# A change to a kernel

A Trainium2 kernel in Tile. Each change is traced through the code before it is run; then its result is given, and at the end why.

## The inputs

From the reference program:

~~~python
D_MODEL = 2048
BATCH = 1
SEQ = 512
DEPTH = 2
N_META = 16
GRID_W = 64
EPS = 1e-5
N_EVEN = (DEPTH + 1) // 2
N_ODD = DEPTH // 2
SSD_HEAD_DIM = 64
SSD_WIDTH = D_MODEL
SSD_HEADS = SSD_WIDTH // SSD_HEAD_DIM
SSD_GROUPS = 8
SSD_STATE = 128
SSD_GN = SSD_GROUPS * SSD_STATE
SSD_CONV = 5
SSD_CONV_CH = SSD_WIDTH + 2 * SSD_GN
CHUNK = 128
CONV_WIDTH = D_MODEL
CONV_KERNEL = 31
IN_E_SIZES = (SSD_WIDTH,
              SSD_WIDTH,
              SSD_GN,
              SSD_GN,
              SSD_HEADS,
              SSD_HEADS,
              CONV_WIDTH,
              CONV_WIDTH,
              CONV_WIDTH)
IN_E = sum(IN_E_SIZES)
OUT_E = SSD_WIDTH + CONV_WIDTH
NA_HEAD_DIM = 64
NA_WIDTH = D_MODEL
NA_HEADS = NA_WIDTH // NA_HEAD_DIM
NA_KH = 8
NA_KW = 16
IN_O = 4 * NA_WIDTH
kernel_name = "hybrid_ssd_conformer_natten_encoder"
_drawn_inputs = setup_inputs
def setup_inputs(seed: int = 0) -> dict:
    key = jax.random.key(seed)
    ks = jax.random.split(key, 24)
    f32 = jnp.float32
    ne, no = N_EVEN, N_ODD
    def nrm(k, shape, scale):
        return jax.random.normal(k, shape, f32) * scale
    dt0 = jnp.exp(jax.random.uniform(ks[6], (ne, 2, SSD_HEADS), f32, math.log(1e-3), math.log(1e-1)))
    return {
        "x": nrm(ks[0], (BATCH, SEQ, D_MODEL), 1.0),
        "meta_tokens": nrm(ks[1], (N_META, D_MODEL), 1.0),
        "e_norm_g": 1.0 + nrm(ks[2], (ne, D_MODEL), 0.02),
        "e_w_in": nrm(ks[3], (ne, D_MODEL, IN_E), D_MODEL ** -0.5),
        "e_conv_w": nrm(ks[4], (ne, SSD_CONV, SSD_CONV_CH), SSD_CONV ** -0.5),
        "e_conv_b": nrm(ks[5], (ne, SSD_CONV_CH), 0.02),
        "e_dt_bias": dt0 + jnp.log(-jnp.expm1(-dt0)),
        "e_A_log": jnp.log(jax.random.uniform(ks[7], (ne, 2, SSD_HEADS), f32, 1.0, 16.0)),
        "e_D": 1.0 + nrm(ks[8], (ne, SSD_HEADS), 0.1),
        "e_ssd_norm_g": 1.0 + nrm(ks[9], (ne, SSD_WIDTH), 0.02),
        "e_dw_w": nrm(ks[10], (ne, CONV_KERNEL, CONV_WIDTH), CONV_KERNEL ** -0.5),
        "e_dw_b": nrm(ks[11], (ne, CONV_WIDTH), 0.02),
        "e_ln_g": 1.0 + nrm(ks[12], (ne, CONV_WIDTH), 0.02),
        "e_ln_b": nrm(ks[13], (ne, CONV_WIDTH), 0.02),
        "e_w_out": nrm(ks[14], (ne, OUT_E, D_MODEL), OUT_E ** -0.5),
        "o_norm_g": 1.0 + nrm(ks[15], (no, D_MODEL), 0.02),
        "o_w_in": nrm(ks[16], (no, D_MODEL, IN_O), D_MODEL ** -0.5),
        "o_rpb": nrm(ks[17], (no, NA_HEADS, 2 * NA_KH - 1, 2 * NA_KW - 1), 0.1),
        "o_w_out": nrm(ks[18], (no, NA_WIDTH, D_MODEL), NA_WIDTH ** -0.5),
        "final_norm_g": 1.0 + nrm(ks[19], (D_MODEL,), 0.02),
    }
def setup_inputs(seed=0):
    import zlib
    import numpy as np
    out = dict(_drawn_inputs(seed))
    spreads = {}
    factors = {'e_norm_g': 3.063,
     'e_conv_b': 2.984,
     'e_ssd_norm_g': 4.989,
     'e_dw_b': 7.484,
     'e_ln_g': 8.0,
     'e_ln_b': 8.0,
     'o_norm_g': 8.0,
     'o_rpb': 8.0,
     'final_norm_g': 24.731,
     'e_D': 27.845}
    for name, (base, spread) in spreads.items():
        noise = np.random.default_rng([zlib.crc32(name.encode()), seed]).standard_normal(out[name].shape)
        drawn = base * np.exp(spread * noise) if base else spread * noise
        out[name] = __import__('jax').numpy.asarray(drawn.astype(out[name].dtype))
    for name, factor in factors.items():
        out[name] = (out[name] * factor).astype(out[name].dtype)
    return out
~~~

## The kernel

This version passes the check below. Parts that the changes do not touch are left out, as marked.

~~~python
from collections import deque
from contextlib import ExitStack
import numpy as np
import concourse.bacc as bacc
import concourse.bass as bass
import concourse.tile as tile
from concourse import mybir
from concourse._compat import with_exitstack
from concourse.bass_utils import run_bass_kernel_spmd
F32 = mybir.dt.float32
F32R = mybir.dt.float32r
AF = mybir.ActivationFunctionType
ALU = mybir.AluOpType
P = 128
D = 2048
KT = D // P
# ... lines 17 to 19 left out
S = 512
L = NM + S
HL = L // 2
GW = 64
GR = S // GW
# ... lines 25 to 58 left out
NORMF = 2
# ... lines 60 to 75 left out
def hybrid_encoder(ctx: ExitStack, tc: tile.TileContext, hT, win, wdt, wout, oin, oout, par, con,
# ... lines 77 to 79 left out
    cp = ctx.enter_context(tc.tile_pool(name="cp", bufs=1))
    ring = ctx.enter_context(tc.tile_pool(name="ring", bufs=16))
    wp = ctx.enter_context(tc.tile_pool(name="wp", bufs=3))
    tp = ctx.enter_context(tc.tile_pool(name="tp", bufs=2))
    dr = ctx.enter_context(tc.tile_pool(name="dr", bufs=1, space=bass.MemoryType.DRAM))
    pstack = ctx.enter_context(ExitStack())
    psp = [pstack.enter_context(tc.tile_pool(name="pp", bufs=2, space=bass.MemoryType.PSUM))]
    cst = cp.tile([P, NCON], F32, name="cst")
    prm = cp.tile([P, NPAR], F32, name="prm")
    nc.scalar.dma_start(prm[:, :KT], par[:, :KT])
    nc.scalar.dma_start(cst[:, CON["one"][0]:], con[:, CON["one"][0]:])
    def pool(**kw):
        return tc.tile_pool(reuse_waits="tile", **kw)
    def pr(n, a=0, b=None):
        lo, hi = PAR[n]
        return prm[:, lo + a:(hi if b is None else lo + b)]
    def cn(n):
        lo, hi = CON[n]
        return cst[:, lo:hi]
    ident = cn("id")
    ones = cn("one")
    def h2(ap):
        return ap.rearrange("p (a b) -> p a b", a=2)
    def tok(ap):
        return h2(ap)[:, :, NB:]
    yz_d = dr.tile([KT, P, L], F32, name="yz_d")
    cv_d = dr.tile([KT, P, L], F32, name="cv_d")
    pt_d = dr.tile([KT, P, L], F32, name="pt_d")
    yb_d = dr.tile([KT, P, L], F32, name="yb_d")
    t4_d = dr.tile([KH, P, HL], F32, name="t4_d")
    h1_d = dr.tile([KT, P, L], F32, name="h1_d")
    o_d = dr.tile([KT, P, S], F32, name="o_d")
    vqk_d = dr.tile([3 * KT, P, L], F32, name="vqk_d")
    panels = [wdt]
    glu = lambda i: [win[80 + i], win[64 + i]]
    gcut = [0, 1, 2, 3, 4, 6, 7, 8, 10]
    for g in range(NG):
        for i in range(gcut[g], gcut[g + 1]):
            panels += glu(i)
        panels += [win[32 + g], win[40 + g], win[16 + 2 * g], win[17 + 2 * g], win[2 * g], win[2 * g + 1]]
    for i in range(gcut[NG], KT):
        panels += glu(i)
    panels += [win[48 + m] for m in range(KT)]
    vqk = [(0, 0), (2, 0)] + [(1, p) for p in range(KT)] + [(k, p) for p in range(1, KT) for k in (0, 2)]
    base = (32, 0, 16)
    for seq in ([wout[0, (m + 2 * NORM) % KT] for m in range(KT)], [wout[1, m] for m in range(KT)], [oin[base[k] + p] for k, p in vqk]):
# ... lines 126 to 132 stand in the diff
    pend = deque()
    AHEAD = 3
    wx = [None, None]
    def load(a, hf, pool=None, tag="raw", bufs=3):
        raw = (pool or wp).tile([P, KH, a.shape[2]], F32, name=tag, tag=tag, bufs=bufs)
        nc.sync.dma_start(raw, a[:, hf * KH:(hf + 1) * KH, :])
        return raw
    class Entry:
        def __init__(self, get, issue=None, post=None):
            self.get, self.issue, self.post, self.issued = get, issue, post, False
        def early(self):
            if self.issue and not self.issued:
                self.issued = True
                self.issue()
    def block_ops(pa, pb, last=False):
        s = {}
        def start():
            s["y"] = load(pb, 0, wx[0], "wy", 2)
            nc.gpsimd.dma_start(s["y"], pb[:, KH:, :], accum_op=ALU.add)
        def keep(n, *a):
            s[n] = load(*a)
            return s[n]
        def sum2(o, a, b, op):
            return lambda: nc.vector.tensor_tensor(s[o], s[a], s[b], op=op)
        def second():
            s["d"] = load(pb, 1)
            return s["y"]
        def both():
            keep("a", pa, 0)
            return keep("b", pa, 1, wx[0], "wb", 1)
        def two():
            s["z"] = wx[0].tile([P, KH, P], F32, name="wy", tag="wy", bufs=2)
            sum2("z", "y", "a", ALU.add)()
            sum2("b", "b", "z", ALU.add)()
        def left():
            s["z"] = wx[0].tile([P, KH, P], F32, name="wy", tag="wy", bufs=2)
            sum2("z", "y", "a", ALU.add)()
        def third():
            s["d"] = load(pb, 1)
            return s["z"]
        def fourth():
            s["d"] = load(pb, 1)
            return s["a"]
        if last == 3:
            return [Entry(lambda: keep("a", pa, 0), start, sum2("a", "y", "a", ALU.add)),
                    Entry(lambda: keep("b", pa, 1, wx[0], "wb", 1), None, sum2("b", "b", "a", ALU.add)),
                    Entry(lambda: s["b"]),
                    Entry(fourth, None, sum2("a", "a", "d", ALU.subtract)),
                    Entry(lambda: s["a"]),
                    Entry(lambda: s["y"]),
                    Entry(lambda: s["d"])]
        if last == 2:
            return [Entry(lambda: keep("a", pa, 0), start, left),
                    Entry(lambda: keep("b", pa, 1, wx[0], "wb", 1), None, sum2("b", "b", "z", ALU.add)),
                    Entry(third, None, sum2("z", "z", "d", ALU.subtract)),
                    Entry(lambda: s["z"]),
                    Entry(lambda: s["d"]),
                    Entry(lambda: s["y"]),
                    Entry(lambda: s["b"])]
        if last:
            return [Entry(lambda: keep("d", pb, 1), start),
                    Entry(both, None, two),
                    Entry(lambda: s["b"], None, sum2("d", "z", "d", ALU.subtract)),
                    Entry(lambda: s["a"]),
                    Entry(lambda: s["d"]),
                    Entry(lambda: s["y"]),
                    Entry(lambda: s["z"])]
        return [Entry(lambda: s["y"], start),
                Entry(lambda: keep("a", pa, 0), None, sum2("y", "y", "a", ALU.add)),
                Entry(lambda: keep("b", pa, 1, wx[0], "wb", 1), None, sum2("b", "b", "y", ALU.add)),
                Entry(second, None, sum2("y", "y", "d", ALU.subtract)),
                Entry(lambda: s["y"]),
                Entry(lambda: s["b"]),
                Entry(lambda: s["d"])]
# ... lines 207 to 212 stand in the diff
        e = todo.popleft()
        e.early()
        pend.append((e.get(), e.post))
        for e in list(todo)[:EARLY]:
            if wx[0] is not None:
                e.early()
    def fetch():
        if todo and not pend:
            take()
        raw, post = pend.popleft()
        M = raw.shape[2]
        wh = wp.tile([P, KH, M], F32R, name="wh", tag="wh")
        wl = wp.tile([P, KH, M], F32R, name="wl", tag="wl")
        nc.scalar.activation(wh, raw, AF.Copy)
        def low():
            nc.vector.tensor_tensor(wl, raw, wh.bitcast(F32), op=ALU.subtract)
            halves.append((wh, wl, M))
            if post:
                post()
            if todo:
                take()
        return low
    def sproj(bt, evac, n=HL, order=ORD, bank=BANK, hook=None, mid=None, o=0):
        while len(halves) < AHEAD and (todo or pend):
            fetch()()
        banks = {}
        for i, b in enumerate(order):
            wh, wl, M = halves.popleft()
            new = bank[b] not in banks
            if new:
                banks[bank[b]] = wx[1].tile([P, 512], F32, name="pb", tag="pb")[:, :n]
            hs, ls, lo = bt[b]
            acc = banks[bank[b]]
            for k in range(KH):
                for j, (w, u) in enumerate(((wh, hs[k]), (wh, ls[k]), (wl, hs[k]))):
                    nc.tensor.matmul(acc, w[:, k, :], u[:, lo + o:lo + o + n], start=(new and k == 0 and j == 0),
                                     stop=(k == KH - 1 and j == 2), skip_group_check=not new)
                if mid and k == KH // 2:
                    mid(b)
            evac(b, acc, banks)
            if pend:
                fetch()()
            if hook:
                hook(i)
    def proj(hs, ls, lo=0, N=HL):
        nb = 1 if N > HL else 2
        while len(halves) < AHEAD and (todo or pend):
            fetch()()
        ps = None
        for hf in range(2):
            wh, wl, M = halves.popleft()
            if ps is None:
                ps = psp[0].tile([P, nb, 512], F32, name="ps", tag="ps")
            for k in range(KH):
                kk = hf * KH + k
# ... lines 268 to 271 left out
            if pend:
                fetch()()
# ... lines 274 to 288 left out
        ps = pool.tile([P, 2, 512], F32, name="cs", tag=tag)
# ... lines 290 to 293 left out
    def rstd_row(acc, n, cw, pool, tag, dst=None, nb=2, mid=None):
        m = n // cw
        ps = pool.tile([P, nb, 512], F32, name="cs", tag=tag)
        acc = acc if isinstance(acc, list) else [acc]
# ... lines 298 to 314 left out
        if dst is not None:
            for i, t in enumerate(rows):
                nc.vector.tensor_copy(h2(dst)[:, i * nb:(i + 1) * nb], t)
# ... lines 318 to 320 left out
    spare = [cp.tile([P, L + NM], F32, name=n) for n in ("accl", "accy")]
    accl, accy = (t[:, :L] for t in spare)
# ... lines 323 to 332 left out
    with ExitStack() as c0:
        psb = c0.enter_context(tc.tile_pool(name="psb", bufs=1, space=bass.MemoryType.PSUM))
        sp = c0.enter_context(tc.tile_pool(name="sp", bufs=1))
# ... lines 336 to 341 left out
        wd0 = load(wdt, 0)
        nc.sync.dma_start(first_x[:, 0], hT[0])
        wd1 = load(wdt, 1)
        todo.popleft()
        todo.popleft()
        todo.extendleft([Entry(lambda: wd1), Entry(lambda: wd0)])
        fetch()()
        for tag, n, bufs in (("T", 2, 2), ("T", 2, 2), ("cq", 2, 2), ("cq", 2, 2), ("xb", 4, 1), ("pv", 4, 1)):
            t = first_x if not raws else sp.tile([P, n, L], F32, name="hraw", tag=tag, bufs=bufs)
            for i in range(n):
# ... lines 352 to 354 left out
                raws.append(t[:, i])
                if k in (5, 10):
                    fetch()()
        nc.gpsimd.dma_start(cst[:, :CON["one"][0]], con[:, :CON["one"][0]])
        nc.gpsimd.dma_start(prm[:, KT:], par[:, KT:])
        for k in range(KT):
            h, l = split(raws[k], pr("eg", k, k + 1))
            us.append(h)
            ls.append(l)
        rs0h = h2(rs0)
        def squares(lo, hi):
            for k in range(lo, hi):
                ac, raw = (accy, accl)[k % 2], raws[k]
# ... lines 368 to 378 left out
        def conv5(ps, ct, tag, bufs):
            x = xp[xpi[0] % 2]
            xpi[0] += 1
            nc.vector.tensor_tensor(h2(x[:, 2:L + 2]), ps, rs0h, op=ALU.mult)
# ... lines 383 to 412 left out
        def first_glu():
# ... lines 414 to 418 left out
            nc.vector.tensor_tensor(h2(u[:, 15:L + 15]), pv0, h2(sg0), op=ALU.mult)
            bgc.append(conv31(0, u))
        sg0 = gp.tile([P, L], F32, name="sg", tag="sig", bufs=1)
        v0 = sp.tile([P, L], F32, name="v0", tag="xs", bufs=4)
        ps = proj(us, ls)
        nc.scalar.activation(h2(v0)[:J], ps, AF.Copy)
        squares(0, 8)
        ps = proj(us, ls)
        nc.scalar.activation(h2(sg0), ps, AF.Copy)
        squares(8, KT)
        pp0 = []
        rstd_row([accl, accy], L, CH, psb, "big", rs0, mid=lambda: pp0.append(proj(us, ls)))
# ... lines 431 to 435 left out
        first_b.append(conv5(pb0, 16, "bT", 1))
# ... lines 437 to 482 left out
        for nm, src in (("fcol", fc), ("dcol", dt), ("wcol", wd)):
# ... lines 484 to 488 left out
            cols.append(t)
        fcol, dcol, wcol = cols
        def ssd(g, bT, cT, xs, zs):
# ... lines 492 to 498 left out
            for mk in ("mu", "ml"):
# ... lines 500 to 503 left out
                cbs.append(cb)
# ... lines 505 to 532 left out
            for i in range(2):
                gs, cs = [], []
                for j in range(2):
# ... lines 536 to 539 left out
                    for d in range(2):
# ... lines 541 to 548 left out
                        nc.scalar.activation(h2(cq[:, d]), pf[:, :, :HL], AF.Exp)
# ... lines 550 to 561 left out
                    gs.append(T)
                    cs.append(cq)
                py = psb.tile([P, 2, 512], F32, name="py", tag="big")
                for c in range(NC):
                    sl = slice(c * CH, (c + 1) * CH)
                    terms = [[], []]
                    for j in range(2):
                        hs = slice((2 * i + j) * HD, (2 * i + j + 1) * HD)
                        terms[j].append((xb[:, c, hs], gs[j][:, 0, sl]))
                        if c > 0:
                            terms[j].append((pv[:, c - 1, 0, hs], cs[j][:, 0, sl]))
                        if c < NC - 1:
                            terms[j].append((pv[:, NC - 2 - c, 1, hs], cs[j][:, 1, sl]))
# ... lines 575 to 582 left out
                nc.vector.scalar_tensor_tensor(h2(y), h2(y), pr("dd", ti, ti + 1), py[:, :, :HL], op0=ALU.mult, op1=ALU.add)
                nc.vector.tensor_tensor(y, y, zs[i], op=ALU.mult)
                nc.gpsimd.dma_start(yz_d[ti], y)
                if ti == 0:
                    nc.scalar.activation(accy, y, AF.Square)
                else:
                    nc.scalar.activation(zs[i], y, AF.Square)
                    nc.vector.tensor_tensor(accy, accy, zs[i], op=ALU.add)
# ... lines 591 to 594 left out
        def glu_tile(i):
            ps = proj(us, ls)
            sg = gp.tile([P, L], F32, name="sg", tag="sig", bufs=1)
            nc.vector.tensor_tensor(h2(sg), ps, rs0h, op=ALU.mult)
# ... lines 599 to 604 left out
            nc.vector.tensor_tensor(h2(u[:, 15:L + 15]), ps, h2(sg), op=ALU.mult)
            bgc.append(conv31(i, u))
            step()
        for g in range(NG):
# ... lines 609 to 616 left out
            for i in range(2):
                xs.append(conv5(proj(us, ls), 2 * g + i, "xs", 4))
                step()
            for i in range(2):
                ps = proj(us, ls)
                zt = sp.tile([P, L], F32, name="zt", tag="zt", bufs=2)
                nc.vector.tensor_tensor(h2(zt), ps, rs0h, op=ALU.mult)
                nc.scalar.activation(zt, zt, AF.Silu)
                zs.append(zt)
                step()
            bgs.append(ssd(g, bT, cT, xs, zs))
# ... lines 628 to 633 left out
    def slot(name="srt"):
# ... lines 635 to 643 left out
    with ExitStack() as c1:
# ... lines 645 to 652 left out
        def ln():
            nc.vector.tensor_scalar_mul(h2(mu), colsum([accl], psb, "cs"), 1.0 / D)
            yield 600
            for i in range(KT):
# ... lines 657 to 659 left out
                xc.append(t)
                sq = tp.tile([P, L], F32, name="sq", tag="st", bufs=2)
                if i == 0:
                    nc.scalar.activation(acq, t, AF.Square)
                else:
                    nc.scalar.activation(sq, t, AF.Square)
                    nc.vector.tensor_tensor(acq, acq, sq, op=ALU.add)
# ... lines 667 to 678 left out
        for m in range(KT):
            ps = proj(us, ls)
            t = zb.tile([P, L], F32, name="zb", tag="zb")
            nc.vector.tensor_tensor(h2(t), ps, rs0h, op=ALU.mult)
            nc.scalar.activation(t, t, AF.Silu)
            zbs.append(t)
            if bgc:
                pump(bgc, 7000)
                if not bgc:
                    bgs.append(ln())
# ... lines 689 to 695 left out
    def load_pair(p, tk, tq, vT, bts, q):
        def two(ap, o, step, n):
            return bass.AP(tensor=ap.tensor, offset=ap.offset + o, ap=[list(ap.ap[0]), [step, 2], [1, n]])
# ... lines 699 to 704 left out
        q.dma_start(h2(tq), tok(vqk_d[3 * p + 1]))
# ... lines 706 to 709 left out
    with ExitStack() as c1:
        sr.append(c1.enter_context(pool(name="sr2", bufs=SRC)))
# ... lines 712 to 715 left out
        def fill(src, g, q=nc.gpsimd):
            hs, ls = [], []
            for k in range(KT):
                t = src(k) if k in near else ready.pop(k) if k in ready else stream(src(k), q)
                h, l = split(t, None if g is None else pr(g, k, k + 1))
                hs.append(h)
                ls.append(l)
# ... lines 723 to 730 left out
        def combos(src, g=None):
            ta, tb = [], []
            add = nc.vector.tensor_tensor
            for k in range(KH):
# ... lines 735 to 747 left out
                ta.append(a)
                tb.append(b)
                yield
            yield ta, tb
        def fourth(hs, ls):
            ts = deque()
            for k in range(0, KH + 4, 2):
                now = [ts.popleft() for _ in range(2 if k >= 4 else 0)]
                for kk in range(k, min(k + 2, KH)):
                    t = slot("sr4")
                    nc.gpsimd.dma_start(t[:, :HL], t4_d[kk])
                    ts.append((hs[kk][:, HL:], ls[kk][:, HL:], t[:, :HL]))
# ... lines 760 to 767 left out
        def merge(x, y, o):
            u = ev.tile([P, HL], F32, name="u2", tag="u2", bufs=2)[:, o:]
            x1, x2, y1, y2 = x[:, o:HL], x[:, HL + o:], y[:, o:HL], y[:, HL + o:]
            vv, st = nc.vector.tensor_tensor, nc.vector.scalar_tensor_tensor
            def evac(n, p, banks):
                if n == 1:
                    nc.scalar.activation(x1, p, AF.Copy)
                elif n == 2:
                    vv(x1, x1, p, op=ALU.add)
                elif n == 6:
                    nc.scalar.activation(u, p, AF.Copy)
                    vv(y2, u, banks["c"], op=ALU.add)
                elif n == 7:
                    st(y2, y2, -1.0, p, op0=ALU.mult, op1=ALU.subtract)
                elif n == 3:
                    vv(x2, u, p, op=ALU.add)
                elif n == 4:
                    st(y1, u, -1.0, p, op0=ALU.mult, op1=ALU.subtract)
            return evac
        def merge_first(x, y, o):
            u = ev.tile([P, HL], F32, name="u2", tag="u2", bufs=2)[:, o:]
            x1, x2, y1, y2 = x[:, o:HL], x[:, HL + o:], y[:, o:HL], y[:, HL + o:]
            vv, st = nc.vector.tensor_tensor, nc.vector.scalar_tensor_tensor
            def evac(n, p, banks):
                if n == 1:
                    nc.scalar.activation(x1, p, AF.Copy)
                elif n == 2:
                    vv(x1, x1, p, op=ALU.add)
                elif n == 6:
                    nc.scalar.activation(u, p, AF.Copy)
                    vv(x2, u, banks["c"], op=ALU.add)
                elif n == 7:
                    st(y2, u, -1.0, p, op0=ALU.mult, op1=ALU.subtract)
                elif n == 5:
                    vv(x2, x2, p, op=ALU.add)
                    vv(y2, y2, p, op=ALU.subtract)
                elif n == 4:
                    st(y1, u, -1.0, p, op0=ALU.mult, op1=ALU.subtract)
            return evac
        def merge_last(x, y):
            x1, x2, y1, y2 = x[:, :HL], x[:, HL:], y[:, :HL], y[:, HL:]
            vv, cp = nc.vector.tensor_tensor, nc.scalar.activation
            def evac(n, p, banks):
                if n == 4:
                    cp(y1, p, AF.Copy, scale=-1.0)
                elif n == 2:
                    cp(x1, p, AF.Copy)
                elif n == 3:
                    cp(x2, p, AF.Copy)
                elif n == 1:
                    vv(x1, x1, p, op=ALU.add)
                elif n == 7:
                    cp(y2, p, AF.Copy, scale=-1.0)
                    vv(y1, y1, p, op=ALU.subtract)
                elif n == 5:
                    vv(x2, x2, p, op=ALU.add)
                    vv(y2, y2, p, op=ALU.subtract)
                elif n == 6:
                    vv(x2, x2, p, op=ALU.add)
                    vv(y1, y1, p, op=ALU.subtract)
                    vv(y2, y2, p, op=ALU.subtract)
# ... lines 829 to 831 left out
        def following(src, g):
            def go(hs, ls):
                filling.append(fill(src, g))
                return filling[0]
            return go
        def phase(src, g, done, n2=KT // 2, after=None, pre=lambda m: None, skip=lambda m: 0):
# ... lines 838 to 849 left out
            for j in range(NORM, n2):
# ... lines 851 to 856 left out
                elif j < n2 - 1:
# ... lines 858 to 869 left out
        def done_a(m, t, ps):
            if m == 0:
                rstd_row(accy, L, CH, wx[1], "pb", rsa, 1)
            if t is None:
                t = ev.tile([P, L], F32, name="cx", tag="xy", bufs=3)
                nc.scalar.activation(h2(t), ps, AF.Copy)
            nc.vector.tensor_tensor(t, t, rsa, op=ALU.mult)
            k = (m + 2 * NORM) % KT
            if m >= 2 * NORM:
                r = res.pop(m)
# ... lines 880 to 882 left out
        acc1 = accy
# ... lines 884 to 891 left out
        def done_b(m, t, ps):
            r0, r1 = res.pop(m)
            if r1 is not None:
                nc.vector.tensor_tensor(r0, r0, r1, op=ALU.add)
            if t is None:
                nc.vector.tensor_tensor(h2(r0), h2(r0), ps, op=ALU.add)
# ... lines 898 to 901 left out
            nc.scalar.activation(h2(r1)[:, :, :NB], h2(r0[:, :NM]), AF.Copy)
            for i in range(2):
                nc.scalar.activation(tok(r1)[:, i].rearrange("p (c r) -> p r c", r=GR),
# ... lines 905 to 910 left out
            else:
                sq = tp.tile([P, L], F32, name="sq1", tag="st", bufs=2)
                nc.scalar.activation(sq, r1, AF.Square)
                nc.vector.tensor_tensor(acc1, acc1, sq, op=ALU.add)
        phase(lambda k: yb_d[k], None, done_b, after=following(lambda k: near.get(k, h1_d[k]), "og"), pre=pre_b)
        rs1, rsq = rs0, rsa
        def done_c(m, t, ps):
            if m == 0:
                rstd_row(acc1, L, CH, wx[1], "pb", rs1, 1)
                nc.vector.tensor_scalar_mul(rsq, rs1, -0.125)
            kind, p = vqk[m]
            cut = tok if kind == 1 else h2
            row = rsq if kind == 1 else rs1
# ... lines 924 to 928 left out
            if m == 4 * NORM:
                tq = tp.tile([P, L], F32, name="tq0", tag="st", bufs=2)[:, :S]
# ... lines 931 to 948 left out
    with ExitStack() as c2:
# ... lines 950 to 954 left out
        for w, (_, n, _, m) in enumerate(WIN):
            bms.append([ak.tile([P, n], F32, name=f"bm{w}{i}") for i in range(4)])
            for t in bms[w]:
                nc.gpsimd.memset(t[:, m:m + NM], 0.0)
        os_ = []
# ... lines 960 to 963 left out
        class Pair:
            def __init__(self, p):
# ... lines 966 to 968 left out
                else:
                    self.vT, self.tk = (ak.tile([P, L + NM], F32, name=n, tag=n, bufs=2) for n in ("vT", "tk"))
                    self.tq = ak.tile([P, S], F32, name="tq", tag="tq", bufs=2)
# ... lines 972 to 974 left out
            def high(self):
                self.kh, self.kl = (ak.tile([P, L + NM], F32R, name=n, tag=n, bufs=2) for n in ("kh", "kl"))
                self.qh, self.ql = (ak.tile([P, S], F32R, name=n, tag=n, bufs=2) for n in ("qh", "ql"))
                nc.scalar.activation(self.kh, self.tk, AF.Copy)
                nc.scalar.activation(self.qh, self.tq, AF.Copy)
            def low(self):
                for l, t, h in ((self.kl, self.tk, self.kh), (self.ql, self.tq, self.qh)):
                    nc.vector.tensor_tensor(l, t, h.bitcast(F32), op=ALU.subtract)
# ... lines 983 to 991 left out
            def bias(self):
                for w in (0, 3, 1, 2):
                    for a in range(2):
                        bm = bms[w][bmi[w] % 4]
                        bmi[w] += 1
                        for at, c0, n in WIN[w][2]:
                            bv = bass.AP(tensor=self.bt[a].tensor, offset=self.bt[a].offset + SOFF[w] - c0,
                                         ap=[list(self.bt[a].ap[0]), [-1, n], [-31, GR]])
# ... lines 1000 to 1032 left out
                    self.pm = ap.tile([NM, 2, 2, P], F32, name="pm", tag="pm", bufs=1)
                    self.po = psb.tile([P, 512], F32, name="po", tag="po", bufs=POB)
                pT = ap.tile([P, 8, P], F32, name="pT", tag="pT", bufs=2)
                pa = psb.tile([P, 512], F32, name="pa", tag="sm", bufs=SMB)
                for i in range(4):
                    w, c = FULL[i]
                    nc.tensor.transpose(pa[:, i * P:(i + 1) * P], sb[:, w, c:c + P], ident)
                pb = psb.tile([P, 512], F32, name="pb", tag="sm", bufs=SMB)
                for i in range(4, 6):
                    w, c = FULL[i]
                    nc.tensor.transpose(pb[:, (i - 4) * P:(i - 3) * P], sb[:, w, c:c + P], ident)
                nc.tensor.transpose(pb[:80, 2 * P:3 * P], sb[:, 0, 128:208], ident)
                nc.tensor.transpose(pb[:80, 3 * P:4 * P], sb[:, 3, 128:208], ident)
                for w, c in META:
                    nc.tensor.transpose(self.po[:NM, (2 * a + w - 1) * P:(2 * a + w) * P], sb[:, w, c:c + NM], ident)
                nc.vector.tensor_copy(pT[:, :4].rearrange("p i q -> p (i q)"), pa)
                nc.scalar.activation(pT[:, 4:6].rearrange("p i q -> p (i q)"), pb[:, :2 * P], AF.Copy)
                nc.scalar.activation(pT[:80, 6:8].rearrange("p i q -> p (i q)"), pb[:80, 2 * P:], AF.Copy)
                nc.vector.tensor_copy(self.pm[:, a].rearrange("p w q -> p (w q)"), self.po[:NM, 2 * a * P:2 * (a + 1) * P])
                self.pT[a] = pT
            def mix(self, o, zt=None):
                for w in range(NWIN):
                    nq = len(PLAN[w])
                    for q, it in enumerate(PLAN[w]):
                        for a in range(2):
                            hs = slice(a * HD, (a + 1) * HD)
                            if it is None:
                                lt, rt = self.vt[:NM, 5, hs], self.pm[:, a, w - 1]
                            else:
                                lt, rt = self.vt[:it[1], it[0], hs], self.pT[a][:it[1], it[2]]
                            nc.tensor.matmul(self.po[hs, w * P:(w + 1) * P], lt, rt, start=(q == 0), stop=(q == nq - 1))
                if zt is None:
                    nc.scalar.activation(o, self.po, AF.Copy)
                else:
                    nc.vector.tensor_tensor(o, self.po, zt, op=ALU.mult)
        def chunks(hs, ls, lo, order):
            ps = psp[0].tile([P, 1, 512], F32, name="ps", tag="ps")[:, 0]
            for hf in range(2):
                wh, wl, M = halves.popleft()
                for c in range(2):
                    for k in range(4 * c, 4 * c + 4):
                        kk = hf * KH + k
                        for j, (w, u) in enumerate(((wh, hs[kk]), (wh, ls[kk]), (wl, hs[kk]))):
                            nc.tensor.matmul(h2(ps) if lo is None else ps, w[:, k, :], tok(u) if lo is None else u[:, lo:lo + S], start=(kk == 0 and j == 0), stop=(kk == KT - 1 and j == 2))
# ... lines 1077 to 1099 stand in the diff
            for k in range(lo, hi):
                tg = tags[k % 7]
                if k < 2:
                    t = spare[k][:, :S]
                elif k < 4:
                    t = tp.tile([P, L], F32, name="ord", tag="st", bufs=2)[:, :S]
                else:
                    t = ak.tile([P, S if tg[-1] == "q" or tg[0] == "q" else L + NM], F32, name="ord", tag=tg, bufs=2)[:, :S]
                nc.sync.dma_start(t, o_d[k])
                rd.append(t)
        def refill(lo, hi):
            for k in range(lo, hi):
                h, l = split(rd[k] if k < KT - 4 else os_[k], n=S)
                hs2.append(h)
                ls2.append(l)
        eng = mybir.EngineType
        with tc.manual_schedule(engines={eng.PE, eng.DVE, eng.Activation, eng.Pool}):
            cur = Pair(0)
            cur.high()
            cur.low()
            cur.bias()
            while len(halves) < AHEAD and (todo or pend):
                fetch()()
            g = filler()
            next(g)
            cur.values()
            next(g)
            cur.scores((0, 3))
            fetch()()
            next(g)
            cur.scores((1, 2))
            next(g)
            for p in range(KT):
                nxt = Pair(p + 1) if p + 1 < KT else None
                o = ap.tile([P, S], F32, name="o", tag="o", bufs=4)
                os_.append(o)
                if p == 0:
                    cur.norm(0)
                    cur.norm(1)
                    gate = ak.tile([P, 1], F32, name="gate")
                    nc.gpsimd.tensor_copy(gate, cur.sb[1][:, NWIN - 1, 0:1])
                if p == 1:
                    nc.gpsimd.tensor_copy(gate, cur.sb[1][:, 2, 0:1])
                if nxt:
                    nxt.bias()
                else:
# ... lines 1146 to 1151 stand in the diff
                    nxt.high()
                low = fetch()
                next(g)
                if nxt:
                    nxt.low()
                else:
                    refill(4, 8)
                low()
                cur.turn(1)
                if nxt:
                    nxt.values()
                next(g)
                if nxt:
                    nxt.scores((0, 3))
                else:
# ... lines 1167 to 1175 stand in the diff
                    nxt.scores((1, 2))
                    if p == KT - 2:
                        refill(2, 4)
# ... lines 1179 to 1186 stand in the diff
                cur = nxt
            refill(14, 16)
            next(g)
            next(g)
            fetch()()
            next(g)
            next(g)
        hs, ls = hs2, ls2
    with ExitStack() as c3:
        psr = c3.enter_context(pool(name="pr", bufs=1, space=bass.MemoryType.PSUM))
        op = c3.enter_context(pool(name="op", bufs=NRES))
        fp = c3.enter_context(pool(name="fp", bufs=1))
# ... lines 1199 to 1205 stand in the diff
        t4s += [t[:, i * SH:(i + 1) * SH] for t in (rsa, rs0, prm[:, lo:]) for i in range(2)]
        def combos():
            ta, tb = [], []
            for k in range(KH):
                x, y = (fp.tile([P, S], F32, name="srf", tag="rr", bufs=7) for _ in range(2))
                nc.sync.dma_start(x, o_d[k])
                nc.sync.dma_start(y, o_d[KH + k])
                vv(x[:, :SH], x[:, :SH], x[:, SH:], op=ALU.subtract)
                vv(x[:, SH:], y[:, SH:], x[:, SH:], op=ALU.subtract)
                vv(y[:, SH:], y[:, SH:], x[:, :SH], op=ALU.add)
                vv(t4s[k], y[:, SH:], y[:, :SH], op=ALU.subtract)
                for t, src, tg in ((ta, x, "ta"), (tb, y[:, SH:], "tb")):
                    h, l = (fp.tile([P, src.shape[1]], F32R, name=tg, tag=tg, bufs=2 * KH) for _ in range(2))
                    if t is tb:
                        nc.scalar.activation(h, src, AF.Copy, scale=-1.0)
                        nc.vector.scalar_tensor_tensor(l, src, -1.0, h.bitcast(F32), op0=ALU.mult, op1=ALU.subtract)
                    else:
                        nc.scalar.activation(h, src, AF.Copy)
                        vv(l, src, h.bitcast(F32), op=ALU.subtract)
                    t.append((h, l))
                yield
            yield ta, tb
        fin = []
        gfirst = (2, 5, 8, 11)
        def square(m, t, lo=0, hi=S):
            if m in (0, 2 * NORMF):
                nc.scalar.activation((accy if m else accl)[:, :S], t, AF.Square)
            else:
                sq = tp.tile([P, L], F32, name="sq2", tag="st", bufs=2)[:, :S]
                nc.scalar.activation(sq[:, lo:hi], t[:, lo:hi], AF.Square)
                if m >= KT - 2 and lo:
                    sqs[1].append(sq)
# ... lines 1238 to 1244 stand in the diff
            if m < KT - NRES:
                nc.sync.dma_start(pt_d[m, :, :S], t)
        def residual(m):
            r = fp.tile([P, S], F32, name="rr", tag="rr", bufs=7)
            nc.gpsimd.dma_start(h2(r), tok(h1_d[m]))
            return r
        gen = combos()
        for m in range(2 * NORMF):
            r1 = residual(m)
            if m < 2:
                ps = first[m]
                if m:
                    fetch()()
            else:
                ps = proj(hs, ls, 0, S)
            t = op.tile([P, S], F32, name="fo", tag="o")
            vv(t, ps, r1, op=ALU.add)
            fin.append(t)
            square(m, t)
            after(m, t)
            for _ in range(KH // (2 * NORMF)):
                next(gen)
        ta, tb = next(gen)
        def fourth():
            for k in range(0, KH, 2):
                for kk in (k, k + 1):
                    h, l, t = hs[kk][:, SH:S], ls[kk][:, SH:S], t4s[kk]
                    nc.scalar.activation(h, t, AF.Copy)
                    vv(l, t, h.bitcast(F32), op=ALU.subtract)
                yield
        t1, t2, t3, t4 = ([a[i] for a in t] for t in (ta, tb) for i in range(2))
        bt = {1: (hs[:KH], ls[:KH], 0), 2: (hs[KH:], ls[KH:], 0), 3: (hs[KH:], ls[KH:], SH), 4: (hs[:KH], ls[:KH], SH),
              5: (t1, t2, 0), 7: (t1, t2, SH), 6: (t3, t4, 0)}
        gen = fourth()
        sum_, rhs_, sqs = {}, {}, [[], []]
        def sums(h):
            sum_[h] = psr.tile([P, 512], F32, name="cs", tag="r", bufs=2)
            for i in range(2):
                parts = [accl, accy] + sqs[h]
                for q, a in enumerate(parts):
                    nc.tensor.matmul(sum_[h][:, i:i + 1], a[:, h * SH + i * P:h * SH + (i + 1) * P], ones[:, 0:1],
                                     start=(q == 0), stop=(q == len(parts) - 1))
            if h == 0:
                invert(0)
        def invert(h):
            r = rhs_[h] = tp.tile([P, 8], F32, name="r8", tag="r8", bufs=2)
            nc.vector.tensor_scalar(r[:, :2], sum_[h][:, :2], 1.0 / D, EPS, op0=ALU.mult, op1=ALU.add)
            nc.scalar.activation(r[:, :2], r[:, :2], AF.Sqrt)
            nc.vector.reciprocal(r[:, :2], r[:, :2])
        rsf = rs0[:, :S]
        rows_ = []
        order = list(reversed(range(KT)))
        def row(h):
            ps = psp[0].tile([P, 1, 512], F32, name="ps", tag="ps")[:, 0, :SH]
            for i in range(2):
                nc.tensor.matmul(ps[:, i * P:(i + 1) * P], rhs_[h][:, i:i + 1].to_broadcast([P, P]), ident, start=True, stop=True)
            nc.scalar.activation(rsf[:, h * SH:(h + 1) * SH], ps, AF.Copy)
            return ps
        def scale(h, rw, ms, qs=(nc.sync, nc.sync)):
            for m in ms:
                t, g = fin[m][h], pr("fg", m, m + 1)
                if m in gfirst:
                    nc.gpsimd.tensor_tensor(t, t, rsf[:, h * SH:(h + 1) * SH], op=ALU.mult)
                else:
                    nc.vector.scalar_tensor_tensor(t, t, g, rw, op0=ALU.mult, op1=ALU.mult)
                qs[m % 2].dma_start(out[m][:, h * SH:(h + 1) * SH], t)
        for j in range(NORMF, KT // 2):
            last, first_ = j == KT // 2 - 1, j == NORMF
            rx, ry = residual(2 * j), residual(2 * j + 1)
            x, y = (op.tile([P, S], F32, name="fo", tag="o") for _ in range(2))
            fin += [x, y]
            u = fp.tile([P, SH], F32, name="u2", tag="u2", bufs=2)
            x1, x2, y1, y2, rx1, rx2, ry1, ry2 = (h for t in (x, y, rx, ry) for h in (t[:, :SH], t[:, SH:]))
            def evac(n, p, banks):
                next(gen, None)
                if n == 1:
                    vv(x1, p, rx1, op=ALU.add)
                elif n == 2:
                    vv(x1, x1, p, op=ALU.add)
                    if last:
                        square(2 * j, x, 0, SH)
# ... lines 1326 to 1343 stand in the diff
                        vv(y1, y1, p, op=ALU.subtract)
                elif n == 5:
                    if last:
                        sums(0)
                        vv(y2, y2, p, op=ALU.subtract)
                        vv(x2, x2, p, op=ALU.add)
                        square(2 * j + 1, y, SH, S)
                    elif first_:
                        vv(y2, y2, p, op=ALU.subtract)
                        vv(x2, x2, p, op=ALU.add)
                elif n == 3 and not first_:
                    vv(x2, x2, p, op=ALU.add)
                    if last:
                        square(2 * j, x, SH, S)
                elif n == 4:
                    vv(y1, y1, p, op=ALU.subtract)
                    if last:
                        square(2 * j + 1, y, 0, SH)
                        nc.scalar.activation(accl[:, S:S + 1], y[:, 0:1], AF.Abs)
                        nc.scalar.activation(accl[:, S:S + 1], accl[:, S:S + 1], AF.Sqrt)
                        for m in reversed(range(KT - NRES)):
                            fin[m] = [fp.tile([P, SH], F32, name="fa", tag="tb", bufs=2 * KH), None]
                            nc.sync.dma_start(fin[m][0], pt_d[m, :, :SH])
                        for m in range(KT - NRES, KT):
                            fin[m] = [fin[m][:, h * SH:(h + 1) * SH] for h in range(2)]
            def mid(b):
                if b == 3:
                    rows_.append(row(0))
                    scale(0, rows_[0], order[:4])
            if last:
                manual = c3.enter_context(tc.manual_schedule(engines={eng.PE, eng.DVE, eng.Activation}))
                sproj(bt, evac, SH, order=ORDT, bank=BANKT, mid=mid)
            elif first_:
                sproj(bt, evac, SH, order=ORDF, bank=BANKF)
            else:
                sproj(bt, evac, SH)
            if not last:
                for m, t in ((2 * j, x), (2 * j + 1, y)):
                    square(m, t)
                    after(m, t)
        for m in reversed(range(KT - NRES)):
            fin[m][1] = fp.tile([P, S], F32, name="fb", tag="ta", bufs=2 * KH)[:, :SH]
            nc.sync.dma_start(fin[m][1], pt_d[m, :, SH:S])
        sums(1)
# ... lines 1388 to 1414 left out
def layout(inp):
# ... lines 1416 to 1426 left out
    oout = pan(f["o_w_out"][0], KT)
# ... lines 1428 to 1442 left out
    return [hT, win, wdt, wout, oin, oout, par, _constants(), rpb]
_NAMES = ("hT", "win", "wdt", "wout", "oin", "oout", "par", "con", "rpb")
def kernel(**inputs):
# ... lines 1446 to 1448 left out
    out = nc.dram_tensor("out", (KT, P, S), F32, kind="ExternalOutput").ap()
# ... lines 1450 to 1454 left out
    return np.ascontiguousarray(o).reshape(1, S, D)
~~~

## The check

Each version is built for the chip and then run in the instruction-level simulator with its race detector on. The run must end, and the outputs must be finite and agree with the reference within bounds. A version can fail by a data race, a semaphore race, a deadlock, NaN or inf, wrong values, a read of memory that it has not written, or a refusal by the build. The simulator fills memory that was never written with NaN and refuses most reads of bytes that still belong to an earlier tile. Tile gives a tile its slot at its first write; tiles of one tag take their slots in the order in which the code first writes them, while other ready work may be reordered; a deadlock over slots is found when the kernel is built. The race detector takes semaphore waits and drains, with what follows from them, as order. Queue order serves between TensorE's matmuls and transposes, except in the row-tile case below; on another engine it does not order a compute instruction's write after an earlier compute instruction's read, whatever the distance. It also counts as data races, when nothing orders them, two engines on one PSUM bank and 32-partition quadrant, reads included; two matmuls from different row tiles of one tiling mode into one bank and quadrant; and two Pool instructions in which different Q7 cores both read or both write the same 16 partitions, the cores being counted from each operand's start partition. A wait on an engine's compute instruction covers its earlier compute instructions. Most reads of SBUF or PSUM bytes last written under another tensor's name are refused, padding included.

## Change 1, to the kernel above

~~~diff
--- before.py
+++ after.py
@@ -126,7 +126,7 @@
         panels += seq[:2 * NORM]
         panels += [(seq[2 * j], seq[2 * j + 1], 3 if j == NORM else int(2 * j + 2 == len(seq))) for j in range(NORM, len(seq) // 2)]
     panels += [oin[48 + p] for p in range(KT)]
-    panels += [oout[m] for m in range(2 * NORMF)]
+    panels += [[oout[0], oout[1]]] + [oout[m] for m in range(2, 2 * NORMF)]
     panels += [(oout[2 * j], oout[2 * j + 1], 3 if j == NORMF else 2 * (j == KT // 2 - 1)) for j in range(NORMF, KT // 2)]
     halves = deque()
     todo = deque()
@@ -207,6 +207,8 @@
     for a in panels:
         if isinstance(a, tuple):
             todo.extend(block_ops(*a))
+        elif isinstance(a, list):
+            todo.extend([Entry(lambda b=b, hf=hf: load(b, hf)) for hf in range(2) for b in a])
         else:
             todo.extend([Entry(lambda a=a, hf=hf: load(a, hf)) for hf in range(2)])
     def take():
@@ -1077,23 +1079,30 @@
                     yield ps
         hs2, ls2, zts = [], [], []
         first = [None, None]
+        scaled = []
+        def scale_z():
+            zt = ap.tile([P, S], F32, name="z1", tag="z1", bufs=3)
+            nc.vector.tensor_tensor(h2(zt), h2(scaled.pop()), tok(rs1), op=ALU.mult)
+            zts.append(zt)
         def filler():
             for p in range(KT):
                 for ps in chunks(us, ls, None, p):
+                    scaled[:] = [ps]
                     yield
-                zt = ap.tile([P, S], F32, name="z1", tag="z1", bufs=3)
-                nc.vector.tensor_tensor(h2(zt), h2(ps), tok(rs1), op=ALU.mult)
-                zts.append(zt)
+                if p < KT - 1:
+                    scale_z()
             gs = [chunks(hs2, ls2, 0, i) for i in range(2)]
-            for i in (0, 0, 0, 1, 1, 0, 1, 1):
+            for i in (0, 1) * 4:
                 first[i] = next(gs[i])
                 yield
         def silu(qq):
             for q in qq:
                 nc.scalar.activation(zts[q], zts[q], AF.Silu)
-                if q < KT - 1:
-                    (nc.gpsimd if q < KT - 2 else nc.vector).tensor_tensor(os_[q], os_[q], zts[q], op=ALU.mult)
-                    nc.sync.dma_start(o_d[q], os_[q])
+                if q < KT - 4:
+                    gated(q, nc.gpsimd)
+        def gated(q, e):
+            e.tensor_tensor(os_[q], os_[q], zts[q], op=ALU.mult)
+            nc.sync.dma_start(o_d[q], os_[q])
         tags = ("vT", "tq", "tk", "kl", "kh", "qh", "ql")
         rd = []
         def reload(lo, hi):
@@ -1146,6 +1155,8 @@
                     reload(4, 12)
                 if p:
                     cur.norm(0)
+                    if not nxt:
+                        scale_z()
                     cur.norm(1)
                 cur.turn(0)
                 if nxt:
@@ -1167,9 +1178,11 @@
                     refill(8, 12)
                 if p == KT - 2:
                     reload(0, 4)
-                low = fetch()
+                if nxt:
+                    low = fetch()
                 next(g)
-                low()
+                if nxt:
+                    low()
                 if p == KT - 2:
                     refill(0, 2)
                 if nxt:
@@ -1179,8 +1192,11 @@
                     cur.mix(o)
                 else:
                     silu((KT - 2, KT - 1))
+                    for q in (KT - 4, KT - 3, KT - 2):
+                        gated(q, nc.vector)
                     refill(12, 14)
                     cur.mix(o, zts[p])
+                    fetch()()
                 if p % 2 == 0 and p:
                     silu((p - 2, p - 1))
                 next(g)
@@ -1199,7 +1215,7 @@
         wx[1] = c3.enter_context(pool(name="psf", bufs=4, space=bass.MemoryType.PSUM))
         wx[0] = c3.enter_context(pool(name="wf", bufs=1))
         SH = S // 2
-        vv, gg = nc.vector.tensor_tensor, nc.gpsimd.tensor_tensor
+        vv = nc.vector.tensor_tensor
         nc.sync.dma_start(o_d[KT - 1], os_[KT - 1])
         lo = PAR["cw"][0]
         t4s = [fp.tile([P, SH], F32, name=f"t4{i}") for i in range(2)]
@@ -1238,7 +1254,7 @@
                 elif m < 2 * NORMF or m >= KT - 2:
                     vv(accl[:, lo:hi], accl[:, lo:hi], sq[:, lo:hi], op=ALU.add)
                 else:
-                    gg(accy[:, :S], accy[:, :S], sq, op=ALU.add)
+                    vv(accy[:, :S], accy[:, :S], sq, op=ALU.add)
         def after(m, t):
             if m in gfirst:
                 nc.scalar.activation(t, t, AF.Identity, scale=pr("fg", m, m + 1))
@@ -1326,18 +1342,18 @@
                 elif n == 6:
                     nc.scalar.activation(u, p, AF.Copy)
                     if last:
-                        gg(y1, ry1, u, op=ALU.subtract)
-                        gg(y2, ry2, u, op=ALU.subtract)
-                        gg(x2, u, rx2, op=ALU.add)
+                        vv(y1, ry1, u, op=ALU.subtract)
+                        vv(y2, ry2, u, op=ALU.subtract)
+                        vv(x2, u, rx2, op=ALU.add)
                         return
-                    gg(x2, u, rx2, op=ALU.add)
+                    vv(x2, u, rx2, op=ALU.add)
                     if first_:
                         vv(x2, x2, banks["c"], op=ALU.add)
-                        gg(y2, ry2, u, op=ALU.subtract)
+                        vv(y2, ry2, u, op=ALU.subtract)
                     else:
                         vv(y2, u, banks["c"], op=ALU.add)
-                        gg(y2, ry2, y2, op=ALU.subtract)
-                    gg(y1, ry1, u, op=ALU.subtract)
+                        vv(y2, ry2, y2, op=ALU.subtract)
+                    vv(y1, ry1, u, op=ALU.subtract)
                 elif n == 7:
                     vv(y2, y2, p, op=ALU.subtract)
                     if last:
~~~

### Trace

1. The diff, hunk by hunk.
- Panels: `oout[0]` and `oout[1]` become one list, and a new `isinstance(a, list)` branch emits entries (0,hf0), (1,hf0), (0,hf1), (1,hf1).
- `filler`: the z scaling moves to `scale_z` (tile tag `z1`, `bufs=3`, in `ap`). It is skipped for p=15. The two output projections alternate through `(0, 1) * 4`.
- `silu`: gating happens only for q < 12, on Pool. `gated(q, e)` multiplies `os_[q]` by `zts[q]` and stores it.
- Loop, p=15: `scale_z()` sits between `norm(0)` and `norm(1)`.
- Loop: the third-slot `fetch` runs only if `nxt`. At p=15 it moves after `mix`.
- Loop, p=15: `gated` for 12, 13, 14 on `nc.vector`, after `silu((14, 15))`.
- Final projection: every `gg` on Pool becomes `vv` on Vector (`accy`, `x2`, `y1`, `y2`).

2. Does the panel order match the pops? Generator 0 pops on its 1st and 3rd steps, and so does generator 1. Under `(0, 1) * 4` the pops are gen0 hf0, gen1 hf0, gen0 hf1, gen1 hf1. The list branch yields exactly that order, and `b=b, hf=hf` binds each pair. The weights match.

3. Do `hs2[kk]` and `ls2[kk]` exist when indexed? Four `next(g)` precede the loop and four run per p, so filler yields 61–64 (z of p=15) fall in loop p=14. Steps 65–68 are in loop p=15 and steps 69–72 after it.
- 65 and 66 read kk 0–3, filled at p=14 by `refill(0, 2)` and `refill(2, 4)`.
- 67 and 68 read kk 4–7, filled by `refill(4, 8)` before step 66.
- 69 and 70 read kk 8–11, filled by `refill(8, 12)`.
- 71 and 72 read kk 12–15, filled by `refill(12, 14)` and `refill(14, 16)`.
Every index exists.

4. Does `halves` run dry? It holds 3 before `g` starts. Filler p=0 pops two and one fetch is added, leaving 2 at loop entry. Each ordinary p does +1, -1, +1, -1. At p=15 it goes 2, fetch 3, step 65 pops to 2, step 66 pops to 1, fetch after `mix` gives 2, steps 69 and 70 pop to 0, and the next fetch gives 1. No pop meets an empty queue. For `wh` with 3 slots, the fetch after `mix` reuses the slot of (0,hf0), whose last reader is step 67, already issued. The later one reuses the slot of (1,hf0), last read in step 68. Neither waits on something behind it.

5. Is `scaled` right? Each yield sets `scaled[:] = [ps]`. For p < 15 the next resume pops it. For p=15 yield 64 sets it, and the explicit `scale_z()` at loop p=15 pops it before step 65 runs. One pop per tile, and the `ps` tile is read before generators 0 and 1 take their own.

6. How many `z1` tiles are alive at once? The tag has `bufs=3`. `zts[q]` is first written by the multiply in `scale_z`. Its last reader is the multiply in `gated(q, ...)`, or `mix` for q=15.
- Early trip, loop p=0: `next(g)` writes z0. Loop p=1 writes z1 and p=2 writes z2. At the end of p=2 `silu((0, 1))` gates z0 and z1 on Pool, so z3 in loop p=3 finds a slot that is being released.
- Middle trip, loop p=12: z12 is written at its first `next(g)` while z10 and z11 are alive. At its end `silu((10, 11))` gates both, since 10 and 11 are < 12. Alive: z12.
- Loop p=13: z13 is written. Alive: z12, z13.
- Loop p=14: step 61 writes z14. Alive: z12, z13, z14, all three slots. At its end `silu((12, 13))` runs the Silu, but `if q < KT - 4` is 12 < 12, false, so neither is gated.
- Loop p=15: `scale_z()` asks for a fourth tile, z15.

7. What must free a slot for z15? A tile's slot is released after all its accessors. z12 is still to be read by `gated(q, nc.vector)` for q=12, z13 for q=13 and z14 for q=14. All three stand in the later `else` branch of loop p=15, after `silu((KT - 2, KT - 1))`.

8. Can Vector run those gates before the z15 write? The loop is under `tc.manual_schedule(engines={eng.PE, eng.DVE, eng.Activation, eng.Pool})`, so DVE keeps the written order. The z15 multiply and the three gates are all `nc.vector`. The z15 write waits for a slot, and the gates that would release it stand behind it on the same engine. Also, the gate of z14 needs `silu((14, 15))`, whose second Activation reads z15 itself. That is a cycle. In the version before, z12 and z13 were gated on Pool at the end of p=14, which is why three slots sufficed.

9. Might an unseen line enlarge the pool? The `bufs=3` is given explicitly at the tile call, so the width of `ap` does not change it. Nothing left out between loop p=14 and the `scale_z()` call is shown to read z12 differently; an accessor cannot be removed by an unseen line either.

10. Tag `o`, `bufs=4`: at `mix` of p=15 the live ones are 12, 13, 14, 15, and o11 was gated and stored at p=12. Four slots fit.

11. `gg` to `vv`: the operands are SBUF tiles of equal shape on Vector, which is legal. `vv(x2, u, rx2)` reads `u` written by ScalarE, a tracked dependence. In `square`, `accy` and `sq` are SBUF as well. Values are unchanged.

12. Weighing: indices, weight order, PSUM use and operand legality hold. The `z1` ring needs four live tiles with three slots at loop p=15, and the release lies behind the waiting write in fixed DVE order. This holds on every schedule and would be met while the kernel is being built. The forecast is a slot deadlock.

Verdict before the run: it deadlocks (chance of passing: 4 in 100).

### Result

The version deadlocked.

~~~text
DeadlockException: Deadlock detected!
Tile raw_28909 (needed by I-28910, InstDMACopy from kernel.py::138) is waiting for a slot of tag 'raw' (without tag= or offset=, a tile's tag is its name) of pool 'wp' (bufs=3); all of that tag's slots are held by raw_28600, raw_28758, raw_28859.
Tile z1_28699 (needed by I-28700, InstTensorTensor from kernel.py::1085) is waiting for a slot of tag 'z1' (without tag= or offset=, a tile's tag is its name) of pool 'ap' (bufs=3); all of that tag's slots are held by z1_28018, z1_28256, z1_28488.
If the tiles on a line above must be live at the same time, raise bufs= for their tag or give some of them another tag.
  line 1466, in kernel: with tile.TileContext(nc, schedule_with_timeline_sim=True) as tc:
~~~

## Trying a fix

Steps 6 to 8 found it: z1_28699 is z15, the three holders are z12, z13 and z14. The raw line follows: those subtractions queue behind I-28700 on Vector. One release must precede z15's write; z12, already through Silu, can be gated there without another buffer.

~~~diff
--- before.py
+++ after.py
@@ -1157,4 +1157,5 @@
                     cur.norm(0)
                     if not nxt:
+                        gated(KT - 4, nc.vector)
                         scale_z()
                     cur.norm(1)
@@ -1193,5 +1194,5 @@
                 else:
                     silu((KT - 2, KT - 1))
-                    for q in (KT - 4, KT - 3, KT - 2):
+                    for q in (KT - 3, KT - 2):
                         gated(q, nc.vector)
                     refill(12, 14)
~~~

The gate of z12 needs only `mix` of p=12 and the Silu at the end of p=14, both earlier, so z15 gets its slot and z13, z14, z15 fill the three. No SBUF is added, and `refill(12, 14)` still follows the gate. The raw tiles should drain once Vector moves. The remaining risk is a second fault, in the reordered weights or the final Vector work, hidden by the deadlock. Chance of passing: 85 in 100.

The patched version passed the check.

The run confirms that both waits are gone and that the reordered weights and the final Vector work, which the forecast held open, pass too; the patched version was not run on a chip. The patch cures the fault: with z12 gated first, z13, z14 and z15 fill the three slots. All three late gates stay on Vector. What it gives up is z12's place after `norm(1)`: its gate now stands ahead of z15's multiply.

## Why change 1 failed

The deciding rules stand with the check, in the loop's `tc.manual_schedule` and in `bufs=3`: a tile takes its slot at its first write, a slot cycle is found at build, and Vector, being among the listed engines, keeps its written order. So where both stand on Vector, the read that frees a slot has to be issued before the write that needs it. Before the change, `silu` gated z12 and z13 on Pool at the end of p=14, ahead of that write.

On a chip. The build stops while the instructions are being ordered, so no program exists and nothing reaches a chip.

The trace in hindsight. Steps 6 to 8 decided it. Two details are false. Step 4, "fetch 3, step 65 pops to 2": `halves.append` runs inside `low()`, after `next(g)`, so the count goes 2, 1, then 2; its later values hold. The "+1, -1, +1, -1" it gives an ordinary trip is reversed in the same way, each pop coming before its append, with the same total. Step 8, "the gate of z14 needs `silu((14, 15))`, whose second Activation reads z15 itself": that gate needs only the Silu of `zts[14]`, issued first; the Vector order alone closes the cycle. The `raw` wait was not foreseen. Step 9 leans on left-out lines, and the message bears it out.

To carry over. When a change delays the last read of a tile in a fixed-order loop, count the live tiles of its tag on every trip, the last ones included. Where they exceed the slots, check that the releasing read does not wait for the write that needs the slot, neither through its data nor by standing behind it on an engine that keeps its written order.
